# A change to a kernel

A Trainium2 kernel in raw Bass. Each change is traced through the code before it is run; then its result is given, and at the end why.

## The inputs

From the reference program:

~~~python
D_MODEL = 1024
BATCH = 1
SEQ = 256
DEPTH = 1
CTX_LEN = 256
GRID_W = 64
HEAD_DIM = 64
GQA_HEADS = 8
GQA_KV_HEADS = 2
GQA_GROUP = GQA_HEADS // GQA_KV_HEADS
DIFF_HEADS = 4
DIFF_V_DIM = 2 * HEAD_DIM
MIX_WIDTH = GQA_HEADS * HEAD_DIM + DIFF_HEADS * DIFF_V_DIM
A_Q_COLS = GQA_HEADS * HEAD_DIM
A_KV_COLS = GQA_KV_HEADS * HEAD_DIM
B_QK_COLS = DIFF_HEADS * 2 * HEAD_DIM
B_V_COLS = DIFF_HEADS * DIFF_V_DIM
QKV_COLS = A_Q_COLS + 2 * A_KV_COLS + 2 * B_QK_COLS + B_V_COLS
Q_BLOCK = 128
ROPE_THETA = 10000.0
N_EXPERTS = 32
TOP_K = 4
D_FF = D_MODEL
SWIGLU_ALPHA = 1.702
SWIGLU_LIMIT = 7.0
EXPERT_BLOCK = 128
N_MOD = 6
EPS = 1e-6
DEPTH_2 = 2
N_MIXERS = 2
N_RET = (DEPTH_2 + 1) // 2
N_S5 = DEPTH_2 // 2
RET_HEADS = 4
RET_DK = D_MODEL // RET_HEADS
RET_DV = 2 * RET_DK
RET_QK = RET_HEADS * RET_DK
RET_V = RET_HEADS * RET_DV
RET_PROJ = 2 * RET_QK + 2 * RET_V
RET_CHUNK = 128
ROPE_BASE = 10000.0
S5_GROUP = 16
S5_GROUPS = D_MODEL // S5_GROUP
S5_STATE = 64
def setup_inputs(seed=0):
    out = dict(first_inputs(seed))
    for name, value in second_inputs(seed + 1).items():
        if name != "x":
            out[name + "_2"] = value
    return out
def setup_inputs(seed=0):
    import zlib
    import numpy as np
    out = dict(_drawn_inputs(seed))
    spreads = {}
    factors = {'g_attn': 3.538,
     'gqa_q_norm': 8.0,
     'gqa_k_norm': 8.0,
     'b_router': 3.978,
     'b_in': 8.0,
     'b_out': 8.0,
     's5_lam_re_2': 64.0,
     's5_log_dt_2': 16.211,
     's5_b_re_2': 25.743,
     's5_b_im_2': 24.979,
     's5_c_re_2': 23.706,
     's5_c_im_2': 28.024,
     'ffn_conv_b_2': 5.172,
     'final_norm_g_2': 7.944,
     'diff_subln': 3.825,
     's5_lam_im_2': 5.839}
    for name, (base, spread) in spreads.items():
        noise = np.random.default_rng([zlib.crc32(name.encode()), seed]).standard_normal(out[name].shape)
        drawn = base * np.exp(spread * noise) if base else spread * noise
        out[name] = __import__('jax').numpy.asarray(drawn.astype(out[name].dtype))
    for name, factor in factors.items():
        out[name] = (out[name] * factor).astype(out[name].dtype)
    return out
~~~

## The kernel

This version passes the check below. Parts that the changes do not touch are left out, as marked.

~~~python
from contextlib import ExitStack
import numpy as np
import concourse.bass as bass
from concourse import mybir
F32 = mybir.dt.float32
I32 = mybir.dt.int32
U32 = mybir.dt.uint32
ALU = mybir.AluOpType
ACT = mybir.ActivationFunctionType
AX_X = mybir.AxisListType.X
P = 128
T = 256
TT = T // P
D = 1024
KD = D // P
HD = 64
EPS = 1e-6
N_KEYS = 512
# ... lines 19 to 23 left out
E = 32
# ... lines 25 to 27 left out
PAIRS = E // 2
MAX_JOBS = T * TOP_K // CAP
UP_TILES = 2
# ... lines 31 to 42 left out
LAG = 4
# ... lines 44 to 53 left out
RING = 6
SLAB = 4096
BANK = 512
ARENA = 17040
# ... lines 58 to 72 left out
for _name, _width in (
    ("ident", P), ("ones", P), ("eps", 1), ("pick", 8), ("head_ones", P), ("rope_perm", P), ("rope_cos", T),
    ("rope_sin", T), ("before", P), ("slots", (BLOCKS + 1) * CAP), ("experts", E),
# ... lines 76 to 82 left out
def constants():
    c = np.zeros((P, N_CONST), np.float32)
    def put(name, a):
        at, width = CONST[name]
# ... lines 87 to 106 left out
    put("experts", np.broadcast_to(np.arange(E), (P, E)))
# ... lines 108 to 112 left out
    put("eps", np.full((P, 1), EPS))
# ... lines 114 to 125 left out
MOD_NUMBER = {key: n for n, key in enumerate(MOD_KEYS)}
# ... lines 127 to 151 left out
def plan():
# ... lines 153 to 156 left out
        turn.update(among=banks, next=0)
# ... lines 158 to 170 left out
    for key in MOD_KEYS[:4]:
# ... lines 172 to 183 left out
    for t in range(STEPS):
        for group in ended:
            chunk(("cols", group))
        for key in ATT_SLABS[t]:
            slab(key, 0)
        ended = groups_ending(ATT_SLABS[t])
        if t % 2:
            chunk(("oa", t // 2) if t < 8 else ("ob", (t - 8) // 2))
# ... lines 192 to 195 left out
    chunk(("norm", 2), ("router", 0), ("htok", 0), ("htok", 1), ("htok", 2), ("htok", 3), ("pos", 0),
# ... lines 197 to 229 left out
    chunk(*(("s5y", part) for part in range(S5_PARTS)))
    for s in range(4):
        slab(("glu", s), 2)
    ffn(1)
    chunk(("norm", 8))
# ... lines 235 to 249 stand in the diff
            for n in range(4):
                held.append((queue.pop(0)[0], SLABS[("s5in", 1)] + (2 if n < 2 else 4)))
        if key == ("glu", 2):
            queue = held + queue
        at, freed[key] = queue.pop(0)
        loads[at] += 1
        slot[key], full[key] = at, 16 * loads[at]
        queue.append((at, key))
    return slot, full, freed, [at for at, _ in held]
SLOT, FULL, FREED, HELD = places()
class Steps:
    def __init__(self, eng, sem, base=0):
        self.eng, self.sem, self.base, self.n = eng, sem, base, 0
# ... lines 263 to 268 left out
def transformer_blocks_kernel(nc, small, const, xT, cT, pos, w_ada, w_qkv, w_o, w_router, w_in,
# ... lines 270 to 272 left out
    with ctx:
        def sb(name, shape, dt=F32):
            return ctx.enter_context(nc.sbuf_tensor(name, shape, dt))
        def sem(name):
            return ctx.enter_context(nc.semaphore(name))
        ring = sb("ring", [P, RING, SLAB])
# ... lines 279 to 281 left out
        sq = sb("sq", [P, KD, T])
# ... lines 283 to 290 left out
        arena = sb("arena", [P, ARENA])
        psum = ctx.enter_context(nc.psum_tensor("psum", [P, 8, BANK], F32))
# ... lines 293 to 298 left out
        def flat(ap):
            return ap.rearrange("p a b -> p (a b)")
        class Carve:
            def __init__(self, at=0):
                self.at = at
            def __call__(self, *shape):
                n = int(np.prod(shape))
                a = arena[:, self.at:self.at + n]
# ... lines 307 to 313 left out
        cut = Carve()
# ... lines 315 to 318 left out
        rope_t = cut(2, BANK)
# ... lines 320 to 329 left out
        cut = Carve()
        h_moe = cut(KD, T)
        h_tok = cut(TT, D)
        y_moe = cut(KD, T)
        x_e = cut(KD, P)
        h_cat = cut(4, BANK)
# ... lines 336 to 338 left out
        y_slot = cut(D)
        g_slot = cut(T)
        sel = cut(TT, P)
        gsel = cut(TT, P)
# ... lines 343 to 347 left out
        w_rt = arena[:, ARENA - KD * E:].rearrange("p (a b) -> p a b", b=E)
        b_out_sb = cut(D)
        logits = cut(TT, E)
        top = cut(TT, 8)
        top_i = cut(TT, 8)
        top_f = cut(TT, 8)
        top_e = cut(TT, 8)
        onehot = [rstd[:, n, :].rearrange("p (t r e) -> p t r e", t=TT, r=TOP_K) for n in range(2)]
        mask = cut(TT, E)
        gate = cut(TT, E)
        slot_of = cut(TT, E)
        gates_t = cut(T)
# ... lines 360 to 365 stand in the diff
        rq = cut(8, T)
        rk = cut(8, T)
        rv = cut(TT, 2048)
        rg = cut(16, T)
        cos2 = cut(T)
        sin2 = cut(T)
        rot = cut(2, 2 * T)
        rs = flat(sq[:, 4:6, :])
# ... lines 374 to 376 left out
        cut = Carve(after_h2)
# ... lines 378 to 381 left out
        cut = Carve(after_val)
# ... lines 383 to 386 left out
        state_1 = flat(b_turned.rearrange("p c u i -> p c (u i)")).rearrange("p (c u t) -> p c u t", c=2, t=S5_CHUNKS)
        b_powers = [a.rearrange("p (c u n) -> p c u n", c=2, n=P) for a in (flat(s5_k), ring[:, HELD[2], :])]
        inputs5 = flat(cos_t)
        b_in5 = inputs5[:, 0:1024].rearrange("p (a b c) -> p a b c", a=2, b=8)
        c_in5 = inputs5[:, 1024:2048].rearrange("p (a b c) -> p a b c", a=2, b=S5_PAIRS)
        c_f = [flat(sin_t)[:, 1024 * n:1024 * n + 1024].rearrange("p (a b c) -> p a b c", a=2, b=S5_PAIRS)
               for n in range(2)]
        cut = Carve(after_h2)
# ... lines 395 to 399 left out
        u_lag = flat(u5).rearrange("p (u t) -> p u t", t=S5_CHUNKS)
        y_lag = flat(gl).rearrange("p (u t) -> p u t", t=S5_CHUNKS)
        held = [ring[:, at, :] for at in HELD]
        assert HELD[1] == HELD[0] + 1 and HELD[3] == HELD[2] + 1
        s5_g = flat(ring[:, HELD[0]:HELD[0] + 2, :]).rearrange("p (u c n) -> p u c n", u=S5_PAIRS, c=2)
        s5_c_pow = flat(ring[:, HELD[2]:HELD[2] + 2, :]).rearrange("p (u c n) -> p u c n", u=S5_PAIRS, c=2)
        at = CONST["rope_perm"][0]
# ... lines 407 to 410 left out
        tab_t, tab_u = spare[:, 0:BANK], spare[:, BANK:2 * BANK]
# ... lines 412 to 414 left out
        decay_t = flat(sq[:]).rearrange("p (u t) -> p u t", t=S5_CHUNKS)
# ... lines 416 to 435 left out
        ring_full = [sem(f"ring_full{i}") for i in range(RING)]
# ... lines 437 to 465 left out
        lam_sum = sem("lam_sum")
        top_ready = sem("top_ready")
        top_exp = sem("top_exp")
        mask_ready = sem("mask_ready")
        slots_ready = sem("slots_ready")
# ... lines 471 to 476 stand in the diff
        sin_ready = sem("sin_ready")
        ret_tanh = sem("ret_tanh")
        ret_gate = sem("ret_gate")
        ret_qk = sem("ret_qk")
        ret_s = sem("ret_s")
# ... lines 482 to 522 left out
        class ExpertSems:
            def __init__(self):
                self.product_ready = sem("product_ready")
                self.rows_done = sem("rows_done")
# ... lines 527 to 539 left out
        moe = ExpertSems()
        x_moe = sem("x_after_experts")
        again_full = [sem(f"ring_full_again{j}") for j in range(6)]
        def cols(w, n0, n1):
            return w[:, n0:n1].rearrange("(k p) n -> p k n", p=P)
        def source(key):
            kind, s = (key, 0) if isinstance(key, str) else (key[0], key[-1])
            if kind == "ada":
                return cols(w_ada, BANK * s, BANK * s + BANK)
            if kind == "ada2":
                return cols(w_ada2[key[1]], BANK * s, BANK * s + BANK)
            if kind in QKV_COLS:
                return cols(w_qkv, *QKV_COLS[kind])
            if kind in ("wo0", "wo1"):
                n = int(kind[2])
                return cols(w_o, BANK * n, BANK * n + BANK)
            if kind in ("rq", "rk", "rv", "rg"):
                n = {"rq": 0, "rk": 2, "rv": 4, "rg": 8}[kind] + s
                return cols(w_ret, BANK * n, BANK * n + BANK)
            if kind == "rout":
                return w_rout[s]
            if kind == "up":
                return cols(w_up[key[1]], BANK * s, BANK * s + BANK)
            if kind == "down":
                return w_down[key[1], s]
            if kind == "s5in":
                return cols(w_s5in, BANK * s, BANK * s + BANK)
            assert kind == "glu"
            return cols(w_glu, BANK * s, BANK * s + BANK)
        QKV_COLS = {"qa": (0, 512), "kva": (512, 768), "qb": (768, 1280), "kb": (1280, 1792),
                    "vb": (1792, 2304)}
        def in_ring(slot, src):
            a, b = src.shape[1], src.shape[2]
            return ring[:, slot, 0:a * b].rearrange("p (a b) -> p a b", b=b)
        def in_rows(slot, k_tiles):
            return ring[:, slot, :].rearrange("p (a b) -> p a b", a=k_tiles)
        def slab(key):
            return in_ring(SLOT[key], source(key))
# ... lines 578 to 585 left out
        def read_ready(eng, key):
            eng.wait_ge(acc_ready, CHUNK[key] + 1)
# ... lines 588 to 592 left out
        def slab_left(eng, key):
            if key in MOD_NUMBER:
                eng.wait_ge(rows_used, MOD_NUMBER[key] + 1)
            elif key in EARLY_KEYS:
                eng.wait_ge(rout_ready, key[1] + 1)
            else:
                eng.wait_ge(acc_ready, SLABS[key])
# ... lines 600 to 610 left out
        QK_RSTD = [flat(rstd[:, 0:2, :]), flat(rstd[:, 2:4, :]), flat(sq[:, 6:8, :])]
        X_READY = {2: 1, 3: 2, 5: 3, 6: 4, 7: 5, 8: 6}
        NORMS = {
            0: (ctx_x, h_all[:, :, 0:T], 0, mod[:, 0:8, 1]),
            1: (x, h_all[:, :, T:N_KEYS], 1, mod[:, 0:8, 0]),
            2: (x, h_moe, 2, mod[:, 24:32, 0]),
# ... lines 617 to 637 left out
            return (rows if group < 6 else rows2)[:, group % 2, :]
        block = ctx.enter_context(nc.Block())
        @block.sync
        def _(sp):
            at_decay = CONST["decay"][0]
            sp.dma_start(smalls[:, 0:SMALL_FIRST], small[:, 0:SMALL_FIRST]).then_inc(small_in, 16)
# ... lines 644 to 651 stand in the diff
                return w[:, k_tiles * s:k_tiles * s + k_tiles, :]
            for n, key in enumerate(SLAB_KEYS[:SLABS_1]):
                if n >= RING:
                    slab_left(sp, SLAB_KEYS[n - RING])
                load(n, source(key))
                if n == 3:
                    sp.dma_start(smalls[:, SMALL_FIRST:], small[:, SMALL_FIRST:]).then_inc(small_rest_in, 16)
                if n == 5:
                    sp.dma_start(consts[:, CONST_FIRST:at_decay], const[:, CONST_FIRST:at_decay]
# ... lines 661 to 672 stand in the diff
                        sp.wait_ge(moe.product_ready, i * 6 - 2)
                    elif j < 4:
                        sp.wait_ge(moe.rows_done, i * 4)
                    elif j < 6:
# ... lines 677 to 683 stand in the diff
                if j < 2:
                    sp.wait_ge(moe.product_ready, 6 * PAIRS - 2)
                elif j < 4:
                    sp.wait_ge(moe.rows_done, 4 * PAIRS)
                else:
                    sp.wait_ge(moe.product_ready, 6 * PAIRS)
            def job_left(n, j):
                if j in (3, 5):
                    sp.wait_ge(moe.product_ready, n * 6 + (6 * PAIRS - 6 + j + 1))
                else:
                    sp.wait_ge(moe.rows_done, n * 4 + (4 * PAIRS - 4 + (j + 1 if j < 3 else 4)))
            with sp.If(n_jobs > 0):
                with sp.Fori(0, n_jobs) as i:
                    job = sp.value_load(jobs[0:1, bass.ds(i, 1)], min_val=0, max_val=(BLOCKS - 1) * E)
                    for j in range(6):
# ... lines 699 to 705 stand in the diff
                    job_left(n_jobs, n)
                elif isinstance(FREED[key], int):
# ... lines 708 to 714 stand in the diff
                             x[:, 2 * n:2 * n + 2, :]).then_inc(stored, 16)
            sp.wait_ge(stored, 64)
        @block.tensor
        def _(pe):
            order = {"next": 0, "loop": False}
# ... lines 720 to 727 left out
            def arrived(key):
                pe.wait_ge(ring_full[SLOT[key]], FULL[key])
            def features(key, rhs, per_chunk, k_tiles=KD, m_tiles=4, first=None):
                arrived(key)
                w = slab(key)
                for m in range(m_tiles):
# ... lines 734 to 736 left out
                    width = BANK // per_chunk
                    for k in range(k_tiles):
# ... lines 739 to 742 left out
                        ins = nc.tensor.matmul(bank(c)[:, at:at + n], w[:, k, m * P:m * P + P], r,
                                               start=(k == 0), stop=(k == k_tiles - 1))
# ... lines 745 to 754 left out
            def norm(i):
                begin(("norm", i))
                for k in range(KD):
                    pe.wait_ge(squares_ready, squares(i, k))
                    ins = nc.tensor.matmul(half(("norm", i), 0), con("ones"), sq[:, k, :],
# ... lines 760 to 808 left out
            for i in range(3):
                pe.wait_ge(qk_square, 1 if i < 2 else 2)
                nc.tensor.matmul(psum[:, 4 + i, :], con("head_ones"), flat(sq[:, 2 * i:2 * i + 2, :]),
# ... lines 812 to 814 left out
            for t in range(KEY_TILES):
# ... lines 816 to 820 left out
                for i in ROPES_AFTER[t]:
# ... lines 822 to 828 left out
                    src = flat(q_all[:, 2 * i:2 * i + 2, :]) if i < 4 else k_all[:, i - 4, T:N_KEYS]
                    end(nc.tensor.matmul(bank(("rope", i))[:, 0:src.shape[-1]], con("rope_perm"), src,
# ... lines 831 to 865 left out
            def values_b(j):
                key = ("ob", j)
# ... lines 868 to 912 left out
            for i in range(2):
                pe.wait_ge(qk_square, 3 + i)
                nc.tensor.matmul(psum[:, 4 + i, :], con("ones"), flat(sq[:, 2 * i:2 * i + 2, :]),
# ... lines 916 to 926 left out
            for t in range(TT):
                for k in range(KD):
                    if t == 0:
                        pe.wait_ge(h_ready, H_BASE[2] + k + 1)
                    ins = nc.tensor.matmul(bank(("router", 0))[:, t * E:t * E + E],
                                           h_moe[:, k, t * P:t * P + P], w_rt[:, k, :],
                                           start=(k == 0), stop=(k == KD - 1))
            end(ins)
            for c in range(4):
                begin(("htok", c))
                for m in range(4):
                    k = 4 * (c % 2) + m
                    ins = nc.tensor.transpose(bank(("htok", c))[:, m * P:m * P + P],
                                              h_moe[:, k, (c // 2) * P:(c // 2) * P + P], con("ident"))
# ... lines 941 to 944 left out
            nc.tensor.matmul(b[:, 0:E], con("before"), mask[:, 0, :], start=True, stop=True)
            nc.tensor.matmul(b[:, E:2 * E], con("ones"), mask[:, 0, :], start=True, stop=False)
            nc.tensor.matmul(b[:, E:2 * E], con("before"), mask[:, 1, :], start=False, stop=True)
# ... lines 948 to 951 left out
            for t in range(TT):
# ... lines 953 to 955 left out
            for c in range(4):
                copied(pe, ("htok", c))
            copied(pe, ("pos", 0))
            def gather(s, halves, n):
                width = CAP * halves
                pe.wait_ge(s.sel_ready, n)
                for c in range(2):
                    for m in range(4):
                        k = 4 * c + m
                        for t in range(TT):
                            ins = nc.tensor.matmul(psum[:, c, m * P:m * P + width],
                                                   h_tok[:, t, k * P:k * P + P], sel[:, t, 0:width],
                                                   start=(t == 0), stop=(t == TT - 1))
                    ins.then_inc(s.gather_ready, 1)
            def scatter(s, at, free_at):
                for c in range(4):
                    pe.wait_ge(s.x_free[c % 2], free_at + c // 2)
                    for m in range(2):
                        k = 2 * c + m
                        ins = nc.tensor.matmul(psum[:, 6 + c % 2, m * T:m * T + T],
# ... lines 976 to 982 stand in the diff
                        full(halves * j + e)
                    last = j - j0 == n_slabs - 1
                    order = [(kk, p) for kk in range(k_tiles) for p in banks]
                    if last or halves == 1:
                        order.sort(key=lambda t: t[1])
# ... lines 988 to 998 stand in the diff
                    if not last:
                        ins.then_inc(s.rows_done, 1)
                def up(j):
                    rows(j, x_e, UP_TILES, 4, (0, 1, 2, 3), 0)
                def down(j):
                    rows(j, lin, DOWN_TILES, 2, (4, 5), 4)
                def turn_h(c):
                    pe.wait_ge(s.h_copied, i * 4 + (c + 1))
                    pe.wait_ge(s.x_free[c % 2], i * 4 + (c // 2 + 1))
                    for m in range(4):
                        out, of = psum[:, 6 + c % 2, m * P:m * P + width], h_cat[:, c, m * P:m * P + P]
                        if halves == 2:
# ... lines 1011 to 1019 left out
                gather(s, halves, i + 2)
                pe.wait_ge(s.y_copied, i * 2 + 2)
                scatter(s, 4, i * 4 + 3)
                for t in range(TT):
# ... lines 1024 to 1031 left out
                scatter(s, 0, n * 4 + 1)
            gather(moe, 2, 1)
            pe.wait_ge(bout_in, 16)
            copied(pe, ("gates", 0))
            for k in range(KD):
                ins = nc.tensor.matmul(psum[:, 4 + k // 2, T * (k % 2):T * (k % 2) + T],
# ... lines 1038 to 1054 stand in the diff
                pe.wait_ge(squares_ready, squares(3, k))
                nc.tensor.matmul(half(("norm", 3), 0), con("ones"), sq[:, k, :], start=(k == 0), stop=(k == KD - 1))
                ins = nc.tensor.matmul(psum[:, 4, 0:T], g_square[:, k:k + 1].to_broadcast([P, P]), sq[:, k, :],
                                       start=(k == 0), stop=(k == KD - 1))
            end(ins)
            for s in range(2):
# ... lines 1061 to 1063 left out
            for s in range(4):
                arrived(("rv", s))
                tokens(("rv", s), lambda k, t: h2[:, k, t * P:t * P + P], TT, BANK)
# ... lines 1067 to 1076 left out
            for step in RET_STEPS:
# ... lines 1078 to 1089 left out
                if kind == "rs":
                    for m in range(TT):
# ... lines 1092 to 1094 left out
                elif kind == "ro":
                    c = step[2]
                    if c == 0:
                        pe.wait_ge(ret_s, h + 1)
                        if h == 0:
                            for s in range(4):
                                for t in range(TT):
                                    copied(pe, (("rv", s), t))
                    for m in range(2):
                        for t in range(TT):
# ... lines 1105 to 1113 left out
                else:
                    pe.wait_ge(ret_sq, h + 1)
                    for k in range(4):
                        ins = nc.tensor.matmul(half(step, 0), con("ones"), sq[:, k, :],
# ... lines 1118 to 1123 left out
            for s in range(EARLY_ROUT, 4):
                features(("rout", s), lambda k: rg[:, k, :], 2, k_tiles=16, m_tiles=2)
# ... lines 1126 to 1134 left out
            def turn_g(part):
                pe.wait_ge(s5_b_powers, part // 2 + 1)
                pe.wait_ge(s5_g_copied, part)
                for u in range(PART):
                    for c in range(2):
                        at = (2 * u + c) * P
                        ins = nc.tensor.transpose(flat(psum[:, 4:8, :])[:, at:at + P],
# ... lines 1142 to 1153 left out
            def ffn(layer):
# ... lines 1155 to 1162 left out
                for s in range(8):
                    if layer == 0 and s == 6:
                        sum_k()
                    features(("down", layer, s), lambda k: val[:, k, :], 1, k_tiles=KF, m_tiles=1,
# ... lines 1167 to 1169 left out
            def chunk_inputs(part):
# ... lines 1171 to 1176 left out
                for u in range(PART):
                    for c in range(2):
                        at = (PART * c + u) * S5_CHUNKS
                        ins = nc.tensor.matmul(flat(psum[:, b:b + 2, :])[:, at:at + S5_CHUNKS],
# ... lines 1181 to 1248 left out
        def _(act):
            own = Steps(act, act_step)
            def norm(i):
                src = NORMS[i][0]
                if i == 1:
                    act.wait_ge(x_in, 16)
                elif i == 0:
                    act.wait_ge(ctx_in, 16)
                    read_ready(act, ("norm", 1))
                if i < 2:
                    nc.scalar.activation(sq[:], src[:], ACT.Square).then_inc(squares_ready, 1)
                    return
                for n in range(4):
# ... lines 1262 to 1267 left out
                    nc.scalar.activation(sq[:, 2 * n:2 * n + 2, :], src[:, 2 * n:2 * n + 2, :], ACT.Square
# ... lines 1269 to 1271 left out
            def guesses(pairs, n, signal):
                for out, src in pairs:
                    own.mark(nc.scalar.activation(out, src, ACT.Ln, scale=1.0 / n, bias=con("eps")))
# ... lines 1275 to 1277 left out
            def guess(key, out, width, n, signal):
                read_ready(act, key)
                guesses([(out, bank(key)[:, 0:width])], n, signal)
            def apply(i):
                guess(("norm", i), rstd[:, 0, :], T, D, guess_ready)
# ... lines 1283 to 1320 left out
            def copy(key, out, width=BANK, scale=1.0):
                read_ready(act, key)
                src = bank(key)[:, 0:width]
                if len(out.shape) == 3:
                    src = src.rearrange("p (a b) -> p a b", b=out.shape[2])
# ... lines 1326 to 1331 left out
            nc.scalar.activation(sq[:, 0:4, :], q_all[:, 0:4, :], ACT.Square).then_inc(qk_square, 1)
            nc.scalar.activation(flat(sq[:, 4:6, :]), k_all[:, 0, :], ACT.Square).then_inc(qk_square, 1)
# ... lines 1334 to 1349 left out
            def copy_turned(t, a):
# ... lines 1351 to 1358 left out
                src = psum[:, 6 + n % 2, :].rearrange("p (k t) -> p k t", t=P)
                nc.scalar.activation(turned_at(t, a)[:, :, b * P:b * P + P], src, ACT.Copy).then_inc(pt_ready, 1)
# ... lines 1361 to 1393 left out
            def copy_bank(s, out, src, signal):
                nc.scalar.activation(out, src, ACT.Copy).then_inc(signal, 1)
# ... lines 1396 to 1401 left out
            def experts(s, halves, i):
                width = CAP * halves
                for c in range(4):
                    act.wait_ge(s.product_ready, i * 6 + (c + 1))
                    copy_bank(s, h_cat[:, c, :], psum[:, c, :], s.h_copied)
                act.wait_ge(s.glu_ready, i + 1)
                nc.scalar.activation(tanh_e[:, :, 0:width], glu[:, :, 0:width], ACT.Tanh, scale=ALPHA / 2
                                     ).then_inc(s.tanh_ready, 1)
                gathered(s, halves, i * 2 + 2)
                act.wait_ge(s.gates_turned, i + 1)
                copy_bank(s, g_slot, psum[:, 2, 0:T], s.gates_copied)
                for c in range(2):
                    act.wait_ge(s.product_ready, i * 6 + (4 + c + 1))
                    copy_bank(s, y_slot[:, BANK * c:BANK * c + BANK], psum[:, 4 + c, :], s.y_copied)
# ... lines 1416 to 1423 left out
            act.wait_ge(moe.x_copied, n_jobs * 2 + (2 * PAIRS + 2))
# ... lines 1425 to 1458 left out
            for step in RET_STEPS:
# ... lines 1460 to 1468 left out
                elif kind == "rmean":
# ... lines 1470 to 1472 left out
                    nc.scalar.activation(sq[:, 0:4, :], ro[:], ACT.Square).then_inc(ret_sq, 1)
# ... lines 1474 to 1482 left out
            def copy_k():
                act.wait_ge(s5_zeroed, 1)
                act.wait_ge(s5_k_summed, 1)
                for q in range(4):
                    src = flat(psum[32 * q:32 * q + 32, 4:6, :]).rearrange("p (j n) -> p j n", n=P)
# ... lines 1488 to 1538 left out
            for part in range(S5_PARTS):
                key = (("s5in", part // 2), part % 2)
                read_ready(act, key)
                src = two(bank(key)).rearrange("p m (t a) -> p m t a", a=LAG)
# ... lines 1543 to 1585 left out
        def _(dve):
            own = Steps(dve, dve_step)
            V = nc.vector
            def refine(src, y, v, t, n, guess_sem, count):
# ... lines 1590 to 1595 left out
            def norm(i):
                src, out, row, _ = NORMS[i]
# ... lines 1598 to 1613 left out
            def modulation(group):
# ... lines 1615 to 1617 left out
                if group < 3:
                    src = bank(key)[:, 0:32].rearrange("p (m s c) -> p s m c", s=4, c=2)
# ... lines 1620 to 1622 left out
                else:
                    layer = group // 3 - 1
                    src = bank(key)[:, 0:32].rearrange("p (m n) -> p n m", n=8)[:, 0:4, :]
# ... lines 1626 to 1648 left out
            for i, y in enumerate(QK_RSTD):
                dve.wait_ge(qknorm_ready, i + 1)
                own.link(refine(psum[:, 4 + i, :], y, rope_t[:, 0, :], rope_t[:, 1, :], HD, qk_guess, i + 1))
                src = flat(q_all[:, 2 * i:2 * i + 2, :]) if i < 2 else k_all[:, 0, :]
                V.scalar_tensor_tensor(out=src, in0=src, scalar=sml("g_q" if i < 2 else "g_k"), in1=y,
                                       op0=ALU.mult, op1=ALU.mult).then_inc(q_normed, 1)
            dve.wait_ge(q_normed, 3)
            for n_done, i in enumerate(i for after in ROPES_AFTER for i in after):
                key = ("rope", i)
                read_ready(dve, key)
# ... lines 1659 to 1724 left out
            def add_to_x(key, m0, gate_col, n=2, last=None):
                read_ready(dve, key)
# ... lines 1727 to 1738 left out
            for n, key in enumerate(keys):
# ... lines 1740 to 1744 left out
            read_ready(dve, key)
            read_done(V.tensor_tensor(logits, bank(key)[:, 0:TT * E].rearrange("p (a b) -> p a b", b=E),
                                      over_tiles(sml("b_router"), TT), ALU.add), key)
            copied(dve, key)
            for t in range(TT):
# ... lines 1750 to 1752 left out
            V.tensor_tensor(top_e[:, :, 0:TOP_K], top[:, :, 0:TOP_K],
                            top[:, :, 0:1].to_broadcast([P, TT, TOP_K]), ALU.subtract).then_inc(top_ready, 1)
            shape = [P, TT, TOP_K, E]
# ... lines 1756 to 1759 left out
            own.link(V.tensor_tensor(onehot[0], con("experts").unsqueeze(1).unsqueeze(1).to_broadcast(shape),
# ... lines 1761 to 1765 left out
            own.link(V.tensor_tensor(top_e[:, :, 0:TOP_K], top_e[:, :, 0:TOP_K],
                                     gate_sum[:, 2:4].unsqueeze(2).to_broadcast([P, TT, TOP_K]), ALU.mult))
# ... lines 1768 to 1770 left out
            read_ready(dve, key)
# ... lines 1772 to 1784 left out
            def select(s, halves, experts_of, b):
                for h in range(halves):
                    for t in range(TT):
# ... lines 1788 to 1795 left out
            def experts(s, halves, i, experts_of, b, next_experts, next_b):
                width = CAP * halves
                step = Steps(dve, s.step, i * 9)
                dve.wait_ge(s.rows_done, i * 4 + 1)
                for h in range(2):
                    e = one(experts_of[h % halves])
                    for t in range(TT):
                        step.mark(V.tensor_scalar(gsel[:, t, CAP * h:CAP * h + CAP], block_slots(b),
                                                  slot_of[:, t, e], gate[:, t, e], ALU.is_equal, ALU.mult))
                for h in range(2):
                    ins = V.tensor_copy(bias[:, h, :], sml("b_in").rearrange("p (e k) -> p e k", k=16)
                                        [:, one(experts_of[h % halves]), :].rearrange("p a k -> p (a k)"))
                    step.mark(ins)
                dve.wait_ge(s.step, step.base + step.n)
                select(s, halves, next_experts, next_b)
                for c in range(4):
                    dve.wait_ge(s.x_ready, i * 8 + (c + 1))
                    dst = (glu if c < 2 else lin)[:, 4 * (c % 2):4 * (c % 2) + 4, 0:width]
                    src = psum[:, 6 + c % 2, :].rearrange("p (a b) -> p a b", b=P)[:, :, 0:width]
                    bb = bias[:, 0:halves, 4 * c:4 * c + 4].rearrange("p e k -> p k e")
                    V.tensor_tensor(dst.rearrange("p k (e n) -> p k e n", n=CAP),
                                    src.rearrange("p k (e n) -> p k e n", n=CAP),
                                    bb.unsqueeze(3).to_broadcast([P, 4, halves, CAP]), ALU.add
                                    ).then_inc(s.x_free[c % 2], 1)
                    if c % 2 == 0:
                        continue
                    for bank_free in s.x_free:
                        dve.wait_ge(bank_free, i * 4 + (c // 2 + 2))
                    if c == 1:
                        V.tensor_scalar(glu[:, :, 0:width], glu[:, :, 0:width], LIMIT, None, ALU.min
                                        ).then_inc(s.glu_ready, 1)
                t_e, g_e, l_e = tanh_e[:, :, 0:width], glu[:, :, 0:width], lin[:, :, 0:width]
                step.link(V.tensor_scalar(l_e, l_e, LIMIT, -LIMIT, ALU.min, ALU.max))
                step.link(V.tensor_scalar(l_e, l_e, 0.5, 0.5, ALU.mult, ALU.add))
                dve.wait_ge(s.tanh_ready, i + 1)
                step.link(V.scalar_tensor_tensor(out=t_e, in0=t_e, scalar=1.0, in1=g_e, op0=ALU.add, op1=ALU.mult))
                V.tensor_tensor(l_e, l_e, t_e, ALU.mult).then_inc(s.act_ready, 1)
                add_scattered(s, i * 8 + 4)
                assert step.n == 9
# ... lines 1835 to 1854 left out
            select(moe, 2, (0, 1), 0)
            own.link(V.memset(y_slot, 0.0))
            own.link(V.memset(g_slot, 0.0))
            for c in range(2):
                dve.sem_inc(moe.y_copied, 1)
            for c in range(4):
                dve.wait_ge(bout_ready, c + 1)
                V.tensor_copy(y_moe[:, 2 * c:2 * c + 2, :], two(psum[:, 4 + c, :])).then_inc(bout_read, 1)
# ... lines 1863 to 1868 stand in the diff
            n_flags = (BLOCKS - 1) * E
            own.link(V.tensor_tensor_scan(out=cum, data0=con("ones")[:, 0:n_flags], data1=flat(flags), initial=0.0,
                                          op0=ALU.mult, op1=ALU.add))
            n_list = MAX_JOBS + 2
            cmp = flat(h_moe)[:, 0:n_list * n_flags].rearrange("p (a b) -> p a b", b=n_flags)
            own.link(V.tensor_tensor(cmp, over_tiles(cum, n_list),
                                     con("slots")[:, 0:n_list].unsqueeze(2).to_broadcast([P, n_list, n_flags]),
                                     ALU.is_le))
# ... lines 1877 to 1883 stand in the diff
                at = jobs[0:1, 0:1] if isinstance(i, int) else jobs[0:1, bass.ds(i, 1)]
                job = dve.value_load(at, min_val=0, max_val=(BLOCKS - 1) * E)
                return (job % E, job % E), job // E + 1
            experts(moe, 2, PAIRS - 1, (E - 2, E - 1), 0, *job_at(0))
            n_jobs = dve.value_load(jobs[0:1, MAX_JOBS + 2:MAX_JOBS + 3], min_val=0, max_val=MAX_JOBS)
            with dve.If(n_jobs > 0):
                with dve.Fori(0, n_jobs) as i:
                    experts(moe, 1, i + PAIRS, *job_at(i), *job_at(i + 1))
            last_scattered(moe, n_jobs + PAIRS)
            V.memset(tiny[:, 499:500], 0.0).then_inc(x_ready, 1)
            key = ("norm", 3)
            y, v, t = flat(rstd[:, 0:2, :]), rstd[:, 2:4, :], flat(sq[:, 0:2, :])
            read_ready(dve, key)
            own.mark(V.tensor_scalar(v[:, 0, :], half(key, 0), 1.0 / D, EPS, ALU.mult, ALU.add))
            read_done(V.tensor_scalar(v[:, 1, :], psum[:, 4, 0:T], 1.0 / D, None, ALU.mult), key)
# ... lines 1899 to 1904 left out
            own.link(V.scalar_tensor_tensor(out=t, in0=t, scalar=-0.5, in1=flat(v), op0=ALU.mult, op1=ALU.mult))
# ... lines 1906 to 1928 left out
            for n, (name, dst) in enumerate((("rq", rq), ("rk", rk))):
                for h in range(RET_HEADS):
                    key = ((name, h // 2), h % 2)
                    read_ready(dve, key)
# ... lines 1933 to 1993 left out
            for step in RET_STEPS:
# ... lines 1995 to 1999 left out
                elif kind == "rs":
                    read_ready(dve, key)
                    if h:
                        read_ready(dve, ("ro", h - 1, 1))
# ... lines 2004 to 2007 left out
                elif kind == "rmean":
                    read_ready(dve, key)
# ... lines 2010 to 2014 left out
                elif kind == "rvar":
                    read_ready(dve, key)
# ... lines 2017 to 2021 left out
                    V.scalar_tensor_tensor(out=flat(g), in0=flat(ro), scalar=0.5, in1=flat(g), op0=ALU.mult,
# ... lines 2023 to 2040 left out
            for s, key in enumerate(keys):
# ... lines 2042 to 2045 left out
            def ffn(layer):
# ... lines 2047 to 2073 left out
                for s, key in enumerate(keys):
                    add_to_x(key, s, mod2[:, layer, 40:48], n=1)
                x_complete(keys)
            def finish(layer, m):
# ... lines 2078 to 2082 left out
                v = flat(val[:, 2 * m:2 * m + 2, :])
# ... lines 2084 to 2109 left out
            def from_frame(part):
                out = states[part % 2]
                if part >= 2:
                    read_ready(dve, ("s5y", part - 2))
# ... lines 2114 to 2343 left out
~~~

## The check

Each version is built for the chip and then run in the instruction-level simulator with its race detector on. The run must end, and the outputs must be finite and agree with the reference within bounds. A version can fail by a data race, a semaphore race, a deadlock, NaN or inf, wrong values, a read of memory that it has not written, or a refusal by the build. The simulator fills memory that was never written with NaN and refuses most reads of bytes that still belong to an earlier tile.

## Change 1, to the kernel above

~~~diff
--- before.py
+++ after.py
@@ -235,15 +235,19 @@
     return chunks, bank, use, slabs, rope_uses, before_loop
 CHUNK, BANK_OF, USE, SLABS, ROPE_USES, SLABS_1 = plan()
 SLAB_KEYS = list(SLABS)
-MOE_SLABS = 12 * PAIRS
+EARLY_SLABS = 2
+MOE_SLABS = 12 * PAIRS - EARLY_SLABS
+MOE_0 = SLABS_1 - EARLY_SLABS
+def slot_at(n):
+    return (n + 2) % RING
 def places():
     slot, full, freed = {}, {}, {}
     loads = [0] * RING
     for n in range(SLABS_1 + MOE_SLABS):
-        loads[n % RING] += 1
+        loads[slot_at(n)] += 1
         if n < SLABS_1:
-            slot[SLAB_KEYS[n]], full[SLAB_KEYS[n]] = n % RING, 16 * loads[n % RING]
-    queue = [((SLABS_1 + n) % RING, None) for n in range(RING)]
+            slot[SLAB_KEYS[n]], full[SLAB_KEYS[n]] = slot_at(n), 16 * loads[slot_at(n)]
+    queue = [(slot_at(MOE_0 + n), None) for n in range(RING)]
     held = []
     for key in SLAB_KEYS[SLABS_1:]:
         if key == ("up", 0, 2):
@@ -360,6 +364,8 @@
         assert cut.at <= ARENA - KD * E
         count = tiny[:, 400:432]
         gate_sum = tiny[:, 434:438]
+        at = KD * T + TT * D + KD * T + KD * P
+        early_w = [arena[:, at:at + SLAB].rearrange("p (a b) -> p a b", a=UP_TILES), (flat(h_moe), flat(sq))]
         cut = Carve()
         h2 = cut(KD, T)
         after_h2 = cut.at
@@ -471,6 +477,7 @@
         y_init = sem("y_init")
         over_ready = sem("over_ready")
         bout_ready = sem("bout_ready")
+        early_in = [sem(f"early_in{n}") for n in range(2)]
         bout_read = sem("bout_read")
         pos_ready = sem("pos_ready")
         angle_ready = sem("angle_ready")
@@ -644,8 +651,10 @@
             sp.dma_start(x[:], xT.rearrange("(k p) t -> p k t", p=P)).then_inc(x_in, 16)
             sp.dma_start(consts[:, 0:CONST_FIRST], const[:, 0:CONST_FIRST]).then_inc(const_in, 16)
             sp.dma_start(ctx_x, cT.rearrange("(k p) t -> p k t", p=P)).then_inc(ctx_in, 16)
+            def load_slot(at, src):
+                sp.dma_start(in_ring(at, src), src).then_inc(ring_full[at], 16)
             def load(n, src):
-                sp.dma_start(in_ring(n % RING, src), src).then_inc(ring_full[n % RING], 16)
+                load_slot(slot_at(n), src)
             def expert_source(e, s):
                 w, s, k_tiles = (w_in, s, UP_TILES) if s < 4 else (w_out, s - 4, DOWN_TILES)
                 w = w[bass.ds(e, 1)].rearrange("a (k p) n -> p (a k) n", p=P)
@@ -661,12 +670,20 @@
                                  ).then_inc(const_rest_in, 16)
                 if n == 8:
                     sp.dma_start(consts[:, at_decay:], const[:, at_decay:]).then_inc(decay_in, 16)
-            for j in range(12):
-                if j < RING:
-                    slab_left(sp, SLAB_KEYS[SLABS_1 + j - RING])
+            for q in range(12 - EARLY_SLABS):
+                j = q if q < 2 else q + EARLY_SLABS
+                if q == 4:
+                    read_ready(sp, ("ob", 3))
+                    sp.dma_start(early_w[0], expert_source(0, 1)).then_inc(early_in[0], 16)
+                if q == RING:
+                    read_ready(sp, ("htok", 3))
+                    for kk, out in enumerate(early_w[1]):
+                        sp.dma_start(out, expert_source(1, 1)[:, kk, :]).then_inc(early_in[1], 16)
+                if q < RING:
+                    slab_left(sp, SLAB_KEYS[SLABS_1 + q - RING])
                 else:
-                    sp.wait_ge(moe.rows_done, (j - RING) // 2 + 1)
-                load(SLABS_1 + j, expert_source(j % 2, j // 2))
+                    sp.wait_ge(moe.rows_done, 1 if q < 8 else 3)
+                load(SLABS_1 + q, expert_source(j % 2, j // 2))
             with sp.Fori(1, PAIRS) as i:
                 for j in range(12):
                     if j < 2:
@@ -677,7 +694,7 @@
                         sp.wait_ge(moe.product_ready, i * 6)
                     else:
                         sp.wait_ge(moe.rows_done, i * 4 + (j // 2 - 2))
-                    load(SLABS_1 + j, expert_source(i * 2 + j % 2, j // 2))
+                    load(MOE_0 + j, expert_source(i * 2 + j % 2, j // 2))
             sp.wait_ge(over_ready, 1)
             n_jobs = sp.value_load(jobs[0:1, MAX_JOBS + 2:MAX_JOBS + 3], min_val=0, max_val=MAX_JOBS)
             def last_pair_left(j):
@@ -699,7 +716,7 @@
                         last_pair_left(j)
                         job_left(i, j)
                         src = expert_source(job % E, j)
-                        sp.dma_start(in_ring((SLABS_1 + j) % RING, src), src).then_inc(again_full[j], 16)
+                        sp.dma_start(in_ring(slot_at(MOE_0 + j), src), src).then_inc(again_full[j], 16)
             for n, key in enumerate(SLAB_KEYS[SLABS_1:]):
                 if n < RING:
                     last_pair_left(n)
@@ -708,7 +725,7 @@
                     sp.wait_ge(acc_ready, FREED[key])
                 else:
                     slab_left(sp, FREED[key])
-                load(SLOT[key], source(key))
+                load_slot(SLOT[key], source(key))
             for n in range(4):
                 sp.wait_ge(act_g, 2 * n + 2)
                 sp.dma_start(outT.rearrange("(k p) t -> p k t", p=P)[:, 2 * n:2 * n + 2, :],
@@ -976,7 +993,7 @@
                                                y_slot[:, k * P:k * P + P], g_slot,
                                                start=True, stop=True)
                     ins.then_inc(s.x_ready, 1)
-            def experts(s, halves, i, full, ring_slot):
+            def experts(s, halves, i, full, tile):
                 width = CAP * halves
                 def rows(j, act, k_tiles, n_slabs, banks, j0):
                     for e in range(halves):
@@ -988,11 +1005,11 @@
                     for kk, p in order:
                         k = k_tiles * (j - j0) + kk
                         for e in range(halves):
-                            w = in_rows(ring_slot(halves * j + e), k_tiles)
+                            w = tile(halves * j + e, k_tiles, kk)
                             at = CAP * (e if halves == 2 else k % 2)
                             n0 = BANK * (p - banks[0])
                             ins = nc.tensor.matmul(psum[at:at + CAP, p, :], act[:, k, CAP * e:CAP * e + CAP],
-                                                   w[:, kk, n0:n0 + BANK], start=(k < 3 - halves),
+                                                   w[:, n0:n0 + BANK], start=(k < 3 - halves),
                                                    stop=(k >= KD - 3 + halves))
                         if last and kk == k_tiles - 1:
                             ins.then_inc(s.product_ready, 1)
@@ -1038,17 +1055,31 @@
                                        b_out_sb[0:E, k * P:k * P + P], gates_t[0:E, :], start=True, stop=True)
                 if k % 2:
                     ins.then_inc(bout_ready, 1)
-            with pe.Fori(0, PAIRS) as i:
+            def tile_in_ring(j, k_tiles, kk):
+                return in_rows(slot_at(MOE_0 + j), k_tiles)[:, kk, :]
+            def first_full(j):
+                if j in (2, 3):
+                    pe.wait_ge(early_in[j - 2], 16 * (j - 1))
+                else:
+                    n = SLABS_1 + j if j < 2 else MOE_0 + j
+                    pe.wait_ge(ring_full[slot_at(n)], 16 * (n // RING + 1))
+            def first_tile(j, k_tiles, kk):
+                if j == 2:
+                    return early_w[0][:, kk, :]
+                if j == 3:
+                    return early_w[1][kk]
+                return in_rows(slot_at(SLABS_1 + j if j < 2 else MOE_0 + j), k_tiles)[:, kk, :]
+            experts(moe, 2, 0, first_full, first_tile)
+            with pe.Fori(1, PAIRS) as i:
                 def full(j):
-                    n = SLABS_1 + j
-                    pe.wait_ge(ring_full[n % RING], i * 32 + 16 * (n // RING + 1))
-                experts(moe, 2, i, full, lambda j: (SLABS_1 + j) % RING)
+                    n = MOE_0 + j
+                    pe.wait_ge(ring_full[slot_at(n)], i * 32 + 16 * (n // RING + 1))
+                experts(moe, 2, i, full, tile_in_ring)
             pe.wait_ge(over_ready, 1)
             n_jobs = pe.value_load(jobs[0:1, MAX_JOBS + 2:MAX_JOBS + 3], min_val=0, max_val=MAX_JOBS)
             with pe.If(n_jobs > 0):
                 with pe.Fori(0, n_jobs) as i:
-                    experts(moe, 1, i + PAIRS, lambda j: pe.wait_ge(again_full[j], i * 16 + 16),
-                            lambda j: (SLABS_1 + j) % RING)
+                    experts(moe, 1, i + PAIRS, lambda j: pe.wait_ge(again_full[j], i * 16 + 16), tile_in_ring)
             last_scatter(moe, n_jobs + PAIRS)
             begin(("norm", 3))
             for k in range(KD):
@@ -1863,6 +1894,7 @@
             dve.wait_ge(bout_read, 4)
             for c in range(2):
                 dve.sem_inc(moe.x_free[c], 1)
+            experts(moe, 2, 0, (0, 1), 0, (2, 3), 0)
             for b in range(1, BLOCKS):
                 own.mark(V.tensor_scalar(flags[:, b - 1, :], count, float(CAP * b), None, ALU.is_gt))
             dve.wait_ge(dve_step, own.n)
@@ -1877,7 +1909,7 @@
             own.mark(V.tensor_reduce(jobs_f[:, 0:n_list], cmp, AX_X, ALU.add))
             own.link(V.tensor_copy(jobs_f[:, n_list:n_list + 1], cum[:, n_flags - 1:n_flags]))
             V.tensor_copy(jobs, jobs_f).then_inc(over_ready, 1)
-            with dve.Fori(0, PAIRS - 1) as i:
+            with dve.Fori(1, PAIRS - 1) as i:
                 experts(moe, 2, i, (i * 2, i * 2 + 1), 0, (i * 2 + 2, i * 2 + 3), 0)
             dve.wait_ge(over_ready, 1)
             def job_at(i):
~~~

### Trace

1. Hunks in order.
- Constants and `places`: `EARLY_SLABS = 2`, `MOE_SLABS` = 190, `MOE_0 = SLABS_1 - 2`, and a ring slot of `(n + 2) % 6`.
- `early_w`: arena columns from 7168, plus `h_moe` and `sq`.
- `early_in`: two new semaphores.
- SP: `load_slot`, a first-pair loop over `q`, two early load groups, and new slot indices in the pair, job and later-slab loads.
- PE: `tile(j, k_tiles, kk)` replaces `ring_slot`. Pair 0 is peeled from `Fori`.
- DVE: pair 0 is peeled and placed before the flags. The loop becomes `Fori(1, PAIRS - 1)`.

2. Do the slots after the experts still agree? The old expert base was `SLABS_1 % 6`. The new one is `slot_at(MOE_0) = SLABS_1 % 6`, so `queue` lists the same slots and the `HELD` asserts see the same values. `loads` counts SLABS_1 + 190 entries. The next index is MOE_0 + 192, and 192 is a multiple of 6, so the next slot is the queue's head. Each slot gets one load per six indices, so index n is load n//6+1 of its slot, which is what `FULL` needs.

3. SP first pair. q = 0,1 give j = 0,1, and q = 2..9 give j = 4..11. The load index is SLABS_1+q, which for j >= 4 equals MOE_0+j. `first_full` and `first_tile` use SLABS_1+j for j < 2 and MOE_0+j for j >= 4, and they wait for 16*(n//RING+1). Writer and reader match.

4. Slot reuse in pair 0. `rows_done` rises after rows 0, 1, 2 and 4, and row r reads tiles 2r and 2r+1.
- q = 6,7 replace q = 0,1 (tiles 0,1). This needs rows_done 1, and the wait is 1.
- q = 8,9 replace q = 2,3 (tiles 4,5). This needs row 2, so rows_done 3, and the wait is 3.

5. Pair loop, i = 1.
- j = 0,1 replace tiles 6,7 of pair 0 at MOE_0+6 and +7. Row 3 is the last up slab, and `product_ready` >= 4 = 1*6-2 covers it.
- j = 2,3 replace tiles 8,9, covered by rows_done 4.
- j = 4,5 replace tiles 10,11, covered by product_ready 6.
- j = 6,7 replace this pair's tiles 0,1 at rows_done 5, and j = 10,11 replace tiles 4,5 at 7.

PE waits for `i * 32 + 16 * (n // RING + 1)` with n = MOE_0+j. Adding 12i indices is 2i loads, so this holds for i = 1, 8 and 15. The job loads and `tile_in_ring` both use `slot_at(MOE_0 + j)`.

6. Shapes of the early tiles. Tiles 2 and 3 are experts 0 and 1 with s = 1, matching `expert_source(0, 1)` and `(1, 1)`. A slab is 2 by 2048. `early_w[0]` is 4096 columns. `flat(h_moe)` and `flat(sq)` are 8*256 = 2048 each, equal to one `[:, kk, :]` slice. PE slices `w[:, n0:n0 + BANK]` from a 2-D operand, and every `tile` form returns one. `early_in[0]` is awaited at 16. `early_in[1]` is awaited at 32, and two DMAs bring exactly 32, so the full count means both landed. `flat(sq)` is applied without `[:]`. Whether `sb` returns something with `rearrange` is not settled by the printed lines.

7. Who owns arena 7168..11264 when `early_w[0]` lands? In the expert carve, h_moe ends at 2048, h_tok at 4096, y_moe at 6144 and x_e at 7168. The range is then h_cat and the following omitted cuts. `h_cat` is written by ACT after `product_ready` >= c+1, raised by the last up slab. PE read tile 2 in row 1, and matmuls complete in program order as the Trainium skill's TensorE page says, so this write is ordered. DVE writes `glu` and `lin` only after `x_ready`, which follows `h_copied`.

8. Is that range free on the attention side at `read_ready(sp, ("ob", 3))`? The cuts before `rope_t` are left out. From uses, h_all is 8*512 = 4096, q_all 8*256 = 2048, k_all 5*512 = 2560, and values 4 tiles of 640 = 2560. Summed in that order, k_all and the values span 6144..11264, and `rope_t` would begin at 11264, exactly where the early tile ends. Scores and values are all read by PE before the end of ("ob", 3). This is an inference, but the exact fit supports the wait chosen. If the attention output or scratch lay there, it would be a race.

9. Could SP's new waits deadlock? At q = 4 the original `slab_left` names the second-to-last slab before the experts, probably wo0, which is used after ob 3. PE reaches ob 3 without any expert slab. At q = 6 SP waits for ("htok", 3), for which PE needs no expert weight. Loads q = 0..5 are issued by then. No cycle shows.

10. `h_moe` and `sq` as tile 3. The router and htok transposes are the printed PE readers of h_moe, all before htok 3 completes. For `sq`, norm 2's squares are consumed by PE before `h_ready`, hence before the router. Later, `cmp = flat(h_moe)...` is a DVE write that used to precede pair 0. It would have destroyed the tile. It now follows `experts(moe, 2, 0, ...)`, whose `x_ready` waits come after `product_ready`, past row 1. ACT's norm 3 squares come after all pairs. The omitted top-k lines might use `sq`, but the printed scratch is `rstd` and `tiny`.

11. The peeled DVE pair. It follows both `sem_inc` calls on x_free and the first `select`. Python ints serve `one` and `select`, as in `select(moe, 2, (0, 1), 0)`. PE's pair 0 needs `sel_ready` 2, posted by this call's select of (2, 3). `over_ready` is awaited by PE and SP only after the pair loops, so delaying it cannot block pair 0. Steps bases are i*9, with 0 for the peel and 9 for i = 1. The trips are 0, 1..14 and 15, so 16 pairs on DVE. PE has 0 and 1..15.

12. Do the late flags collide with anything? `flags` and `cum` are allocated in omitted lines. PE may be in pair 0's down rows, reading `lin`, while DVE computes them. Storage inside `lin` would race. Formerly PE could already run pair 0's up rows beside these writes, so they cannot sit in x_e or h_cat. The printed lines do not place them in lin.

13. Weighing. Slot indices, counts, reuse waits and trip counts agree throughout. The riskiest new access is the DMA into arena 7168..11264, closed as far as shown by `read_ready(sp, ("ob", 3))`. Next is tile 3 in h_moe against `cmp`, closed by placing `experts(moe, 2, 0, ...)` ahead of the scan. The remaining risk is omitted scratch placement, which would show as a data race. The forecast is a pass.

Verdict before the run: it passes the check (chance of passing: 82 in 100).

### Result

The version passed the check. It also gave the right result on a Trainium2 chip.

## Why change 1 passed

A near version failed with a data race:

~~~text
RaceCondition: Single-core race (core 0)
WRITE(ring) without proper synchronization with prior op WRITE(ring) that updates ring_full_again2 to 16, but this WRITE only waited on ring_full_again2 >= 0. Both are SDMA packets (numbered per (queue, engine) ring, over the whole run, in the order their producers registered them): prior is packets on HWDGE queue of SP (qSPDynamicHW) engines 0,1,2,3,4,5,6,7,8,9,10,11,12,13,14,15 (#233 on engine 0); current is packets on HWDGE queue of SP (qSPDynamicHW) engines 0,1,2,3,4,5,6,7,8,9,10,11,12,13,14,15 (#237 on engine 0): same ring (engine 0), but no packet from #233 up to (not including) #237 car [cut]
[cut]
~~~

From that version to this one:

~~~diff
--- before.py
+++ after.py
@@ -652,6 +652,8 @@
             sp.dma_start(consts[:, 0:CONST_FIRST], const[:, 0:CONST_FIRST]).then_inc(const_in, 16)
             sp.dma_start(ctx_x, cT.rearrange("(k p) t -> p k t", p=P)).then_inc(ctx_in, 16)
+            def load_slot(at, src):
+                sp.dma_start(in_ring(at, src), src).then_inc(ring_full[at], 16)
             def load(n, src):
-                sp.dma_start(in_ring(slot_at(n), src), src).then_inc(ring_full[slot_at(n)], 16)
+                load_slot(slot_at(n), src)
             def expert_source(e, s):
                 w, s, k_tiles = (w_in, s, UP_TILES) if s < 4 else (w_out, s - 4, DOWN_TILES)
@@ -724,5 +726,5 @@
                 else:
                     slab_left(sp, FREED[key])
-                load(SLOT[key], source(key))
+                load_slot(SLOT[key], source(key))
             for n in range(4):
                 sp.wait_ge(act_g, 2 * n + 2)
~~~

The easiest break is the load of the slabs after the experts. `SLOT[key]` is already a ring slot, while `load(n, src)` takes a load index. In the earlier kernel `load` used `n % RING`, which leaves 0 to 5 unchanged, so passing a slot was harmless. With `slot_at(n)` equal to `(n + 2) % RING` it would shift every slot by two. `load_slot(SLOT[key], source(key))` uses the slot as it is, for both the address and `ring_full[at]`.

The near version called `load(SLOT[key], source(key))`. Its first later slab belongs in `slot_at(MOE_0)` but went to `slot_at(MOE_0 + 2)`, the slot that job tile 2 had filled under `again_full[2]`. SP had waited through `last_pair_left(0)` and `job_left(n_jobs, 0)`, which release tile 0, not tile 2.

The message reports exactly that: a ring write after the write that raised `ring_full_again2`, waited on only at >= 0. Packets #233 and #237 on engine 0 are likely job tile 2 and this slab, with tiles 3, 4 and 5 between.

The rule is in the code: slot and wait must name the same tile. The Trainium skill's DMA page adds that sharing a queue does not order two DMAs. The near version's effect on a chip was not run.

The trace in hindsight. The forecast was right. Steps 2 to 5 and step 11 carried most of it: slot bases, load counts, reuse waits and trips recount correctly. Step 2 stopped at `queue` and `FULL`, however. No step followed `load_slot(SLOT[key], source(key))`, the line whose absence breaks the near version; step 13's "agree throughout" was therefore wider than the work. Steps 7 and 12 rested on left-out cuts, step 8 on an assumed order and sizes, step 9 on "probably wo0", and step 6 on `flat(sq)` without `[:]`. The pass settles the build doubt in step 6 and shows no race from the placements in steps 7, 8, 10 and 12 in the simulator; the exact layout of step 8 remains unshown.

To carry over. When a ring's index-to-slot mapping gains an offset, check each caller of the load helper for whether it passes a load index or an already mapped slot. A modulo that was harmless when applied twice no longer is.
